# A change to a kernel

A Trainium2 kernel in Tile for eight cores. Each change is traced through the code before it is run; then its result is given, and at the end why.

## The inputs

From the reference program:

~~~python
D_MODEL = 2048
BATCH = 1
SEQ = 512
DEPTH = 1
N_META = 16
GRID_W = 64
Q_BLOCK = 128
HEAD_DIM = 128
MIX_WIDTH = D_MODEL
A_WIDTH = MIX_WIDTH // 2
A_HEADS = A_WIDTH // HEAD_DIM
A_KV_HEADS = 2
A_GROUP = A_HEADS // A_KV_HEADS
B_WIDTH = MIX_WIDTH - A_WIDTH
B_V_DIM = HEAD_DIM
B_QK_DIM = HEAD_DIM // 2
B_HEADS = B_WIDTH // B_V_DIM
ROPE_THETA = 10000.0
NORM_EPS = 1e-6
A_Q_COLS = A_HEADS * HEAD_DIM
A_KV_COLS = A_KV_HEADS * HEAD_DIM
A_GATE_COLS = A_WIDTH
B_QK_COLS = B_HEADS * 2 * B_QK_DIM
B_V_COLS = B_HEADS * B_V_DIM
B_GATE_COLS = B_WIDTH
IN_PROJ_SIZES = (A_Q_COLS, A_KV_COLS, A_KV_COLS, A_GATE_COLS,
                 B_QK_COLS, B_QK_COLS, B_V_COLS, B_GATE_COLS)
IN_PROJ_WIDTH = sum(IN_PROJ_SIZES)
SPLIT_POINTS = tuple(int(c) for c in np.cumsum(IN_PROJ_SIZES)[:-1])
kernel_name = "hybrid_gqa_axial_diffattn_alibi_sandwich"
_drawn_inputs = setup_float32
def setup_float32(seed: int = 0) -> dict:
    key = jax.random.key(0)
    ks = jax.random.split(key, 13)
    f32 = jnp.float32
    return {
        "x": jax.random.normal(ks[0], (BATCH, SEQ, D_MODEL), f32),
        "meta_tokens": jax.random.normal(ks[1], (N_META, D_MODEL), f32),
        "pre_norm_g": 1.0 + 0.02 * jax.random.normal(ks[2], (DEPTH, D_MODEL), f32),
        "w_in": jax.random.normal(ks[3], (DEPTH, D_MODEL, IN_PROJ_WIDTH), f32) * D_MODEL ** -0.5,
        "q_norm_g": 1.0 + 0.02 * jax.random.normal(ks[4], (DEPTH, HEAD_DIM), f32),
        "k_norm_g": 1.0 + 0.02 * jax.random.normal(ks[5], (DEPTH, HEAD_DIM), f32),
        "lambda_q1": 0.1 * jax.random.normal(ks[6], (DEPTH, B_QK_DIM), f32),
        "lambda_k1": 0.1 * jax.random.normal(ks[7], (DEPTH, B_QK_DIM), f32),
        "lambda_q2": 0.1 * jax.random.normal(ks[8], (DEPTH, B_QK_DIM), f32),
        "lambda_k2": 0.1 * jax.random.normal(ks[9], (DEPTH, B_QK_DIM), f32),
        "subln_g": 1.0 + 0.02 * jax.random.normal(ks[10], (DEPTH, B_V_DIM), f32),
        "w_out": jax.random.normal(ks[11], (DEPTH, MIX_WIDTH, D_MODEL), f32) * MIX_WIDTH ** -0.5,
        "post_norm_g": 1.0 + 0.02 * jax.random.normal(ks[12], (DEPTH, D_MODEL), f32),
    }
def setup_float32(seed=0):
    import zlib
    import numpy as np
    out = dict(_drawn_inputs(seed))
    spreads = {}
    factors = {'q_norm_g': 25.986,
     'k_norm_g': 21.807,
     'lambda_q1': 3.014,
     'lambda_k2': 8.0,
     'subln_g': 9.347,
     'post_norm_g': 35.769}
    for name, (base, spread) in spreads.items():
        noise = np.random.default_rng([zlib.crc32(name.encode()), seed]).standard_normal(out[name].shape)
        drawn = base * np.exp(spread * noise) if base else spread * noise
        out[name] = __import__('jax').numpy.asarray(drawn.astype(out[name].dtype))
    for name, factor in factors.items():
        out[name] = (out[name] * factor).astype(out[name].dtype)
    return out
def setup_inputs():
    return {k: jnp.asarray(v).astype(jnp.bfloat16) for k, v in setup_float32(0).items()}
~~~

## The kernel

This version passes the check below.

~~~python
import math
import numpy as np
import concourse.bass as bass
import concourse.tile as tile
from concourse import mybir
from concourse.libnrt import PhysicalAddress, get_dma_mask_from_physical, logical_to_physical_core_id
from concourse.masks import make_identity
BF = mybir.dt.bfloat16
F32 = mybir.dt.float32
ACT = mybir.ActivationFunctionType
ALU = mybir.AluOpType
AX = mybir.AxisListType
G = [list(range(8))]
EPS = 1e-6
D = 2048
KT = 16
NB = 4
TO_ROOT = (3,)
QA, KA, VA, GA, QB, KB, VB, GB = 0, 1024, 1280, 1536, 2560, 3584, 4608, 5632
ORDER = """
kb0:m2 kb1 bias lam1 subs kbm:m1 lamE kTe:A lam2 qb0:m0 kTm vA:A kN qb1 kn qa0:m2 qz:A kR:G S0:s gb0:m0 t00
t10 qa1 e00 e10 S1:s gb1 qs0 t01 qs1 qr0 t11 gb2 e01 rr0 qn0:D e11 rp0:G KX:t1 S2:s qR0:G KXe:A rr1 gb3 t02
t12 qa2:m2 e02 a0 gbE rp1:G qa3 e12 gbM:D a1 gbL QX0:t1 T0:t0 rr2 S3:s gbX Te0:D rp2:G ga0:m1 QXe0:A t03 qs3
qs2 a2 T1:t1 e03 ga1 gbG Te1:A t13 P0:m0 qr1 T2:t1 o20 SA0:s qn1:D or0:A e13 Te2:D N0:m0 qR1:G P1:m2 m0 ga2
nl0 o21 rr3 ea0 rp3:D N1:m0 ga3 a3 nl1 og0 ne1 m1 ne0 T3:t1 ob0 gaE or1:D P2:m0 Te3:D og1 QX1:t0 ea1 gaM:D ob1
P3:m2 rl0 o22 ra0:D sB0 gaL rl1 ra1:D TA0:t1 o23 QXe1:D gaX or3:D SA1:s TAe0:D or2:A og3 gaG N3:m2 og2 PA0:m0
nl3 TA1:t1 ne3 pg0 ob_0:m1 m2 TAe1:A sA0 ob3 m3 ea2 PA1:m0 ob_1:m2 pg1 ea3 rl2 ra2:G N2:m0 oa_0 rl3 nl2 sA1
ra3:D ne2 ob2 TA2:t1 ysq0 TA3:t0 sB1 TAe2:A oa_1 ss0 yp0 TAe3:A PA2:m1 ysq1 PA3:m0 pg2 ss1 ys0 pg3 sA2 ob_2:m1
yp1 yl0 sA3 ys1 yl1 fi0 ob_3:m2 fr0 fi1 fr1 oa_2 oa_3 ysq2 ss2 yp2 ysq3 ss3 yp3 ys2 yl2 fi2 ys3 fr2 yl3 fi3
fr3
"""
def input_shard_spec():
    eight = ("core_a", "core_b", "hbm")
    return {"w_out": (None, None, eight), "post_norm_g": (None, eight), "meta_tokens": (eight, None)}
def rope_tables():
    inv = 10000.0 ** (-np.arange(0, 64, 2, dtype=np.float32) / 64.0)
    t = np.arange(512)
    row = (t // 64).astype(np.float32)[:, None] * inv[None]
    col = (t % 64).astype(np.float32)[:, None] * inv[None]
    ang = np.concatenate([row, col], 1)
    both = np.stack([np.cos(ang), np.sin(ang)], 0).astype(np.float32)
    return both.reshape(2, 4, 128, 64).transpose(2, 0, 1, 3).copy()
def kernel(tc, ins, outs):
    nc = tc.nc
    E = mybir.EngineType
    SYNC = mybir.DependencyInfo(mybir.DependencyClass.Sync, mybir.DependencyReason.DATA)
    def after(a, b):
        tc.add_manual_dep(a.ins, b.ins.name, SYNC, reason="order")
    x = ins["x"][0]
    w = ins["w_in"][0].rearrange("(t p) c -> p t c", p=128)
    w_out = ins["w_out"][0].rearrange("(t p) c -> p t c", p=128)
    out = outs[0][0]
    rope_d = nc.inline_tensor(rope_tables(), name="rope_tab")
    slope_d = nc.inline_tensor(
        (-(2.0 ** -(np.arange(8, dtype=np.float32) + 1.0))).reshape(8, 1).astype(np.float32), name="slope_tab"
    )
    with (
        tc.sbuf_pool(name="c", bufs=1) as cp,
        tc.sbuf_pool(name="wk", bufs=2) as wp,
        tc.sbuf_pool(name="w3", bufs=3) as w3,
        tc.tile_pool(name="tp", bufs=1, space=bass.MemoryType.PSUM) as tpp,
        tc.tile_pool(name="mm", bufs=1, space=bass.MemoryType.PSUM) as mmp,
        tc.tile_pool(name="sp", bufs=1, space=bass.MemoryType.PSUM) as spp,
    ):
        hs = [cp.tile([128, 4, 64], BF, name=f"hs{c}") for c in range(4)]
        hms = cp.tile([128, KT, 2], BF, name="hms")
        hmr = cp.tile([128, 8, KT, 2], BF, name="hmr")
        hc = [cp.tile([128, 4, 512], BF, name=f"hc{c}") for c in range(4)]
        kvm = cp.tile([128, 5, 64], BF, name="kvm")
        kvall = cp.tile([128, 8, 5, 64], BF, name="kvall")
        obs = [cp.tile([128, 2, 128], BF, name=f"obs{b}") for b in range(2)]
        obr = [cp.tile([128, 8, 2, 128], BF, name=f"obr{b}") for b in range(2)]
        oas = [cp.tile([128, 128], BF, name=f"oas{b}") for b in range(NB)]
        oar = [cp.tile([128, 8, 128], BF, name=f"oar{b}") for b in range(NB)]
        sss = [cp.tile([128, 1], F32, name=f"sss{b}") for b in range(NB)]
        ssr = [cp.tile([128, 8, 1], F32, name=f"ssr{b}") for b in range(NB)]
        fs = [cp.tile([128, 256], BF, name=f"fs{b}") for b in range(NB)]
        fr = [cp.tile([128, 8, 256], BF, name=f"fr{b}") for b in range(NB)]
        for b in TO_ROOT:
            nc.vector.memset(fr[b][:], 0.0)
        shared = hc + [hmr, kvall] + obr + oar + ssr + fr
        with (
            tc.manual_schedule(),
            tc.collective(replica_groups=G, shared_outs=[t[:] for t in shared], sems=len(shared) + 1) as cc,
        ):
            kernel_body(nc, tc, cc, ins, after, x, w, w_out, out, rope_d, slope_d, cp, wp, w3, tpp, mmp, spp,
                        hs, hms, hc, hmr, kvm, kvall, obs, obr, oas, oar, sss, ssr, fs, fr)
def kernel_body(nc, tc, cc, ins, after, x, w, w_out, out, rope_d, slope_d, cp, wp, w3, tpp, mmp, spp,
                hs, hms, hc, hmr, kvm, kvall, obs, obr, oas, oar, sss, ssr, fs, fr):
    sem_i = [0]
    local = cc.sems[-1]
    ninc = nc.gpsimd.remote_dma_broadcast_local_sem_inc
    def to_root(dst, src):
        sem = cc.sems[sem_i[0]]
        sem_i[0] += 1
        for arm in tc.SwitchCoreId([mybir.EngineType.Pool], n=128):
            rank = arm.logical % 8
            first = arm.logical - rank
            phys = [logical_to_physical_core_id(first + r, arm.node_id_4) for r in range(8)]
            masks = [get_dma_mask_from_physical(p, phys[0]) for p in phys]
            root = PhysicalAddress.from_phys(phys[0], node_id=arm.node_id_4)
            cc.remote_dma(dst[:, rank], src, remote_sem=sem, pid=root.pnc, routing_id=arm.pa.rid, dma_engine_mask=masks[rank])
            if rank == 0:
                cc.wait_inc(sem, sum(m.bit_count() for m in masks), acquire=[dst])
    def bcast(dst, src, pat):
        sem = cc.sems[sem_i[0]]
        sem_i[0] += 1
        inc = cc.remote_dma_broadcast_einops(dst, src, remote_sem=sem, repeat=pat)
        cc.wait_inc(sem, inc, acquire=[dst])
    nc.scalar.preload_act_table_set("natural_log_exp_and_others")
    wz = cp.tile([128, 512], BF, name="wz")
    nc.vector.memset(wz[:], 0.0)
    def warm(n, cols=512):
        pw = spp.tile([128, 512], F32, name="s")
        for _ in range(n):
            nc.tensor.matmul(pw[:, 0:cols], lhsT=wz[:, 0:128], rhs=wz[:, 0:cols], start=True, stop=True)
    warm(5)
    xs = cp.tile([66, D], BF, name="xs")
    pid = nc.sync.partition_id()
    nc.sync.dma_start(out=xs[0:64, :], in_=x[bass.ds(pid * 64, 64), :])
    nc.scalar.dma_start(out=xs[64:66, :], in_=ins["meta_tokens"][:, :])
    g16 = cp.tile([128, 128], BF, name="g16")
    nc.vector.memset(g16[:], 0.0)
    nc.scalar.dma_start(out=g16[0:16, :], in_=ins["pre_norm_g"][0].rearrange("(t p) -> t p", p=128))
    dpid = nc.vector.partition_id()
    apid = nc.scalar.partition_id()
    wkv = cp.tile([128, KT, 192], BF, name="wkv")
    wq = {n: cp.tile([128, KT, 128], BF, name=f"w{n}") for n in ("kb", "qb", "qa", "gb", "ga")}
    wo = cp.tile([128, KT, 256], BF, name="wo")
    xcol = cp.tile([128, 4, 256], BF, name="xcol")
    kvoff = KA + (pid // 4) * 128 + ((pid // 2) % 2) * 256 + (pid % 2) * 64
    for h in range(2):
        k = slice(8 * h, 8 * h + 8)
        nc.sync.dma_start(out=wkv[:, k, 64:192], in_=w[:, k, bass.ds(VB + pid * 128, 128)])
        nc.sync.dma_start(out=wkv[:, k, 0:64], in_=w[:, k, bass.ds(kvoff, 64)])
    ident = cp.tile([128, 128], BF, name="ident")
    ones = cp.tile([128, 128], BF, name="ones")
    make_identity(nc, ident[:])
    gain = cp.tile([128, 2, 128], BF, name="gain")
    rope = cp.tile([128, 2, 4, 64], F32, name="rope")
    lamv = cp.tile([128, 4, 64], BF, name="lamv")
    subc = cp.tile([128, 1], BF, name="subc")
    slope = cp.tile([128, 1], F32, name="slope")
    pg = cp.tile([128, 256], BF, name="pg")
    mT = cp.tile([128, KT, 128], BF, name="mT")
    nc.gpsimd.memset(mT[:], 0.0)
    nc.gpsimd.memset(ones[:], 1.0)
    epsc = cp.tile([128, 1], F32, name="epsc")
    nc.vector.memset(epsc[:], EPS)
    def rsqrt(dst, src, n):
        t = wp.tile([src.shape[0], src.shape[1]], F32, name="rs_t")
        nc.scalar.activation(t[:], src, ACT.Ln, bias=epsc[0 : src.shape[0], 0:1], scale=1.0 / n)
        nc.scalar.activation(dst, t[:], ACT.Exp, scale=-0.5)
    gT = cp.tile([128, KT], BF, name="gT")
    pt = tpp.tile([128, 128], BF, name="t0")
    nc.tensor.transpose(pt[:], g16[:], ident[:])
    nc.vector.tensor_copy(gT[:], pt[:, 0:KT])
    warm(7)
    ssx = cp.tile([66, 2], F32, name="ssx")
    rx = cp.tile([66, 2], F32, name="rx")
    xq = cp.tile([66, 2, 1024], BF, name="xq")
    nc.scalar.activation(xq[:, 0, :], xs[:, 0:1024], ACT.Square, accum_out=ssx[:, 0:1])
    nc.vector.tensor_tensor_reduce(out=xq[:, 1, :], in0=xs[:, 1024:2048], in1=xs[:, 1024:2048], scale=1.0 / D, scalar=EPS, op0=ALU.mult, op1=ALU.add, accum_out=ssx[:, 1:2])
    nc.scalar.activation(rx[:, 0:1], ssx[:, 0:1], ACT.Ln, bias=ssx[:, 1:2], scale=1.0 / D)
    nc.scalar.activation(rx[:, 1:2], rx[:, 0:1], ACT.Exp, scale=-0.5)
    dh = cp.tile([66, 66], BF, name="dh")
    dl = cp.tile([66, 66], BF, name="dl")
    nc.vector.tensor_scalar(out=dh[:], in0=ident[0:66, 0:66], scalar1=rx[:, 1:2], scalar2=None, op0=ALU.mult)
    nc.vector.scalar_tensor_tensor(out=dl[:], in0=ident[0:66, 0:66], scalar=rx[:, 1:2], in1=dh[:], op0=ALU.mult, op1=ALU.subtract)
    ev = None
    for c in range(4):
        pt = tpp.tile([128, 4, 66], F32, name=f"t{1 - c}") if c < 2 else mmp.tile([128, 4, 66], F32, name=f"m{c - 2}")
        for i in range(4):
            kt = 4 * c + i
            nc.tensor.matmul(pt[:, i, :], lhsT=xs[:, 128 * kt : 128 * kt + 128], rhs=dh[:], start=True, stop=False)
            nc.tensor.matmul(pt[:, i, :], lhsT=xs[:, 128 * kt : 128 * kt + 128], rhs=dl[:], start=False, stop=True)
        ev = nc.vector.tensor_tensor(out=hs[c][:], in0=pt[:, :, 0:64], in1=gT[:, 4 * c : 4 * c + 4].unsqueeze(2).broadcast_to([128, 4, 64]), op=ALU.mult)
        nc.vector.tensor_tensor(out=hms[:, 4 * c : 4 * c + 4, :], in0=pt[:, :, 64:66], in1=gT[:, 4 * c : 4 * c + 4].unsqueeze(2).broadcast_to([128, 4, 2]), op=ALU.mult)
        sem = cc.sems[sem_i[0]]
        sem_i[0] += 1
        inc = 0
        for i in range(4):
            inc += cc.remote_dma_broadcast_einops(hc[c][:, i, :].rearrange("p (r f) -> p r f", r=8), hs[c][:, i, :], remote_sem=sem, repeat="R p f -> S p R f", local_sem=local)
        cc.wait_inc(sem, inc, acquire=[hc[c][:]])
    bcast(hmr[:], hms[:], "R p k f -> S p R k f")
    ld = []
    def load(o, i):
        d = nc.sync.dma_start(out=o, in_=i)
        if len(ld) < 3:
            after(d, ev)
        else:
            after(d, ld[-3])
        ld.append(d)
    load(slope[:], slope_d[bass.ds(pid, 1), 0].partition_broadcast(128))
    load(rope[:], rope_d[:, :, :, :])
    nc.sync.dma_start(out=subc[:], in_=ins["subln_g"][0].rearrange("(p f) -> p f", f=1))
    nc.sync.dma_start(out=pg[:], in_=ins["post_norm_g"][0].partition_broadcast(128))
    for n, o in (("kb", KB), ("qb", QB), ("qa", QA), ("gb", GB), ("ga", GA)):
        for h in range(2):
            k = slice(8 * h, 8 * h + 8)
            load(wq[n][:, k, :], w[:, k, bass.ds(o + pid * 128, 128)])
    for h in range(2):
        load(wo[:, 8 * h : 8 * h + 8, :], w_out[:, 8 * h : 8 * h + 8, :])
    load(xcol[:], x[:, bass.ds(pid * 256, 256)].rearrange("(j p) c -> p j c", p=128))
    nc.gpsimd.dma_start(out=gain[:, 0, :], in_=ins["q_norm_g"][0].partition_broadcast(128))
    nc.gpsimd.dma_start(out=gain[:, 1, :], in_=ins["k_norm_g"][0].partition_broadcast(128))
    for i, n in enumerate(("lambda_q1", "lambda_k1", "lambda_q2", "lambda_k2")):
        nc.gpsimd.dma_start(out=lamv[:, i, :], in_=ins[n][0].partition_broadcast(128))
    dist = cp.tile([128, 912], F32, name="dist")
    biasT = cp.tile([128, 912], F32, name="biasT")
    nc.gpsimd.iota(dist[:], pattern=[[-1, 912]], base=400, channel_multiplier=1, allow_small_or_imprecise_dtypes=True)
    nc.gpsimd.tensor_scalar(out=dist[:], in0=dist[:], scalar1=slope[:, 0:1], scalar2=0.0, op0=ALU.mult, op1=ALU.add)
    cg = cp.tile([128, 2, 4, 128], F32, name="cg")
    sg = cp.tile([128, 2, 4, 128], F32, name="sg")
    gq = cp.tile([128, 2, 128], F32, name="gq")
    gn = cp.tile([128, 2, 128], F32, name="gn")
    sc = (1.0 / math.sqrt(128.0), 1.0)
    for i in range(2):
        nc.gpsimd.tensor_scalar(out=gq[:, i, :], in0=gain[:, i, :], scalar1=sc[i], scalar2=0.0, op0=ALU.mult, op1=ALU.add)
        nc.gpsimd.tensor_scalar(out=gn[:, i, :], in0=gain[:, i, :], scalar1=-sc[i], scalar2=0.0, op0=ALU.mult, op1=ALU.add)
    vB = cp.tile([128, 5, 128], BF, name="vB")
    warm(4, 256)
    kv = spp.tile([128, 3, 512], F32, name="s")
    kvo = [kv[:, j // 2, 192 * (j % 2) : 192 * (j % 2) + 192] for j in range(5)]
    for c in range(4):
        for j in range(4):
            for i in range(4):
                kt = 4 * c + i
                nc.tensor.matmul(kvo[j], lhsT=hc[c][:, i, 128 * j : 128 * j + 128], rhs=wkv[:, kt, :], start=kt == 0 and j % 2 == 0, stop=kt == KT - 1, skip_group_check=True)
    nc.vector.tensor_copy(mT[:, :, 0:16].rearrange("p k (r t) -> p r k t", r=8), hmr[:])
    for i in range(2):
        for a in range(2):
            for b in range(2):
                o = slice(64 * a + 32 * b, 64 * a + 32 * b + 32)
                p = slice(64 * a + 32 * (1 - b), 64 * a + 32 * (1 - b) + 32)
                t = slice(32 * a, 32 * a + 32)
                nc.vector.tensor_tensor(out=cg[:, i, :, o], in0=rope[:, 0, :, t], in1=gq[:, i, o].unsqueeze(1).broadcast_to([128, 4, 32]), op=ALU.mult)
                g_ = gn if b == 0 else gq
                nc.vector.tensor_tensor(out=sg[:, i, :, o], in0=rope[:, 1, :, t], in1=g_[:, i, p].unsqueeze(1).broadcast_to([128, 4, 32]), op=ALU.mult)
    for kt in range(KT):
        nc.tensor.matmul(kvo[4], lhsT=mT[:, kt, :], rhs=wkv[:, kt, :], start=kt == 0, stop=kt == KT - 1, skip_group_check=True)
    for j in range(5):
        nc.scalar.activation(kvm[:, j, :], kvo[j][:, 0:64], ACT.Copy)
    bcast(kvall[:], kvm[:], "R p j f -> S p R j f")
    cc.wait_inc(local, 16 * ninc, acquire_for_writing=[t[:] for t in hs], block_collective=True)
    for j in range(5):
        nc.scalar.activation(vB[:, j, :], kvo[j][:, 64:192], ACT.Copy)
    task = {}
    def step(f):
        task[f.__name__] = f
        return f
    def steps(names, f):
        for i, n in enumerate(names):
            task[n] = lambda *args, i=i: f(i, *args)
    eng = {"D": nc.vector, "G": nc.gpsimd}
    def rope_apply(on, dst, src, which, j0):
        e = eng[on]
        n = src.shape[1]
        u = wp.tile([128, 4, 128], F32, name="ru")
        v = wp.tile([128, 4, 128], F32, name="rv")
        e.tensor_tensor(out=u[:, 0:n], in0=src, in1=cg[:, which, j0 : j0 + n], op=ALU.mult)
        s4 = src.rearrange("p j (a b c) -> p (j a) b c", a=2, b=2)
        v4 = v[:, 0:n].rearrange("p j (a b c) -> p (j a) b c", a=2, b=2)
        g4 = sg[:, which, j0 : j0 + n].rearrange("p j (a b c) -> p (j a) b c", a=2, b=2)
        for i in range(2):
            e.tensor_tensor(out=v4[:, :, i, :], in0=s4[:, :, 1 - i, :], in1=g4[:, :, i, :], op=ALU.mult)
        e.tensor_tensor(out=dst, in0=u[:, 0:n], in1=v[:, 0:n], op=ALU.add)
    def copy(on, dst, src):
        if on == "A":
            nc.scalar.activation(dst, src, ACT.Copy)
        else:
            eng[on].tensor_copy(dst, src)
    pst = {}
    def channels(n, kts):
        for kt in kts:
            nc.tensor.matmul(pst[n][:], lhsT=wq[n][:, kt, :], rhs=hc[kt // 4][:, kt % 4, :], start=kt == 0, stop=kt == KT - 1)
    kT = cp.tile([128, 528], BF, name="kT")
    dots = cp.tile([128, 2], F32, name="dots")
    lamj = cp.tile([128, 2, 64], F32, name="lamj")
    elam = cp.tile([128, 2], F32, name="elam")
    nlam = cp.tile([128, 1], F32, name="nlam")
    subs = cp.tile([128, 1], F32, name="subs")
    kTm2 = cp.tile([128, 16], BF, name="kTm2")
    nc.gpsimd.memset(kTm2[0:64, :], 0.0)
    @step
    def kb0(m):
        pst["kb"] = mmp.tile([128, 512], F32, name=m)
        channels("kb", range(8))
    @step
    def kb1():
        channels("kb", range(8, KT))
    @step
    def kbm(m):
        pm = pst["kbm"] = mmp.tile([128, 16], F32, name=m)
        for kt in range(KT):
            nc.tensor.matmul(pm[:], lhsT=wq["kb"][:, kt, :], rhs=mT[:, kt, 0:16], start=kt == 0, stop=kt == KT - 1)
    @step
    def kTe(on):
        copy(on, kT[:, 16:528], pst["kb"][:])
    @step
    def kTm():
        nc.vector.tensor_copy(kT[0:64, 0:16], pst["kbm"][0:64, :])
        nc.vector.tensor_copy(kTm2[64:128, :], pst["kbm"][64:128, :])
    @step
    def bias():
        nc.vector.scalar_tensor_tensor(out=biasT[:], in0=dist[:], scalar=-1.0, in1=dist[:], op0=ALU.mult, op1=ALU.min)
    @step
    def lam1():
        for i in range(2):
            nc.vector.tensor_tensor_reduce(out=lamj[:, i, :], in0=lamv[:, 2 * i, :], in1=lamv[:, 2 * i + 1, :], scale=1.0, scalar=0.0, op0=ALU.mult, op1=ALU.add, accum_out=dots[:, i : i + 1])
    @step
    def lamE():
        nc.scalar.activation(elam[:], dots[:], ACT.Exp)
    @step
    def lam2():
        nc.vector.scalar_tensor_tensor(out=nlam[:], in0=elam[:, 1:2], scalar=-0.2, in1=elam[:, 0:1], op0=ALU.add, op1=ALU.subtract)
    def subs_():
        nc.vector.tensor_scalar(out=subs[:], in0=subc[:], scalar1=0.8, scalar2=None, op0=ALU.mult)
    task["subs"] = subs_
    qT = cp.tile([128, 512], BF, name="qT")
    @step
    def qb0(m):
        pst["qb"] = mmp.tile([128, 512], F32, name=m)
        channels("qb", range(8))
    @step
    def qb1():
        channels("qb", range(8, KT))
    @step
    def qz(on):
        if on == "A":
            nc.scalar.activation(qT[:], pst["qb"][:], ACT.Copy, scale=0.125)
        else:
            nc.vector.tensor_scalar(out=qT[:], in0=pst["qb"][:], scalar1=0.125, scalar2=None, op0=ALU.mult)
    kaT = cp.tile([128, 528], BF, name="kaT")
    vA = cp.tile([128, 5, 128], BF, name="vA")
    kss = cp.tile([128, 5], F32, name="kss")
    krr = cp.tile([128, 5], F32, name="krr")
    kn = cp.tile([128, 5, 128], F32, name="kn")
    kr = cp.tile([128, 5, 128], BF, name="kr")
    gpid = nc.gpsimd.partition_id() if "vA:G" in ORDER else None
    def va_prep(on):
        g4 = ((gpid if on == "G" else apid) // 4) * 4
        for i in range(2):
            copy(on, vA[:, :, 64 * i : 64 * i + 64], kvall[:, bass.ds(g4 + 2 + i, 1), :, :].rearrange("p o j f -> p (o j) f"))
    def ka_norm():
        g4 = (apid // 4) * 4
        for j in range(5):
            ksq = wp.tile([128, 2, 64], F32, name="ksq")
            nc.scalar.activation(ksq[:], kvall[:, bass.ds(g4, 2), j, :], ACT.Square, accum_out=kss[:, j : j + 1])
        rsqrt(krr[:], kss[:], 128.0)
    def ka_mul():
        d4 = (dpid // 4) * 4
        for i in range(2):
            nc.vector.tensor_tensor(
                out=kn[:, :, 64 * i : 64 * i + 64],
                in0=kvall[:, bass.ds(d4 + i, 1), :, :].rearrange("p o j f -> p (o j) f"),
                in1=krr[:].unsqueeze(2).broadcast_to([128, 5, 64]),
                op=ALU.mult,
            )
    def ka_rope(on):
        rope_apply(on, kr[:, 0:4, :], kn[:, 0:4, :], 1, 0)
        eng[on].tensor_tensor(out=kr[:, 4, :], in0=kn[:, 4, :], in1=gq[:, 1, :], op=ALU.mult)
    @step
    def KX(t):
        pt = pst["KX"] = tpp.tile([128, 5, 128], BF, name=t)
        for j in range(5):
            nc.tensor.transpose(pt[:, j, :], kr[:, j, :], ident[:])
    @step
    def KXe(on):
        pt = pst["KX"]
        copy(on, kaT[:, 16:528].rearrange("p (j t) -> p j t", j=4), pt[:, 0:4, :])
        copy(on, kaT[:, 0:16], pt[:, 4, 0:16])
    task.update(vA=va_prep, kN=ka_norm, kn=ka_mul, kR=ka_rope)
    qaT = cp.tile([128, 512], BF, name="qaT")
    qss = cp.tile([128, 4], F32, name="qss")
    qrr = cp.tile([128, 4], F32, name="qrr")
    qn = cp.tile([128, 4, 128], F32, name="qn")
    qr = cp.tile([128, 4, 128], BF, name="qr")
    def qa_pass(j, m=None):
        if j % 2 == 0:
            pst["qa", j // 2] = mmp.tile([128, 2, 128], F32, name=m)
        for kt in range(KT):
            nc.tensor.matmul(pst["qa", j // 2][:, j % 2, :], lhsT=hc[kt // 4][:, kt % 4, 128 * j : 128 * j + 128], rhs=wq["qa"][:, kt, :], start=kt == 0, stop=kt == KT - 1)
    def qa_sq(j):
        qsq = wp.tile([128, 128], F32, name="qsq")
        nc.scalar.activation(qsq[:], pst["qa", j // 2][:, j % 2, :], ACT.Square, accum_out=qss[:, j : j + 1])
    steps(["qa0", "qa1", "qa2", "qa3"], qa_pass)
    steps(["qs0", "qs1", "qs2", "qs3"], qa_sq)
    def qa_rsqrt(h):
        rsqrt(qrr[:, 2 * h : 2 * h + 2], qss[:, 2 * h : 2 * h + 2], 128.0)
    def qa_norm(h, on):
        j = slice(2 * h, 2 * h + 2)
        if on == "A":
            for i in range(2):
                nc.scalar.activation(qn[:, 2 * h + i, :], pst["qa", h][:, i, :], ACT.Copy, scale=qrr[:, 2 * h + i : 2 * h + i + 1])
            return
        nc.vector.tensor_tensor(out=qn[:, j], in0=pst["qa", h][:], in1=qrr[:, j].unsqueeze(2).broadcast_to([128, 2, 128]), op=ALU.mult)
    def qa_rope(h, on):
        j = slice(2 * h, 2 * h + 2)
        rope_apply(on, qr[:, j], qn[:, j], 0, 2 * h)
    def qa_xpose(h, t):
        pt = pst["QX", h] = tpp.tile([128, 2, 128], BF, name=t)
        for j in range(2):
            nc.tensor.transpose(pt[:, j, :], qr[:, 2 * h + j, :], ident[:])
    def qa_evac(h, on):
        copy(on, qaT[:, 256 * h : 256 * h + 256].rearrange("p (j t) -> p j t", j=2), pst["QX", h][:])
    steps(["qr0", "qr1"], qa_rsqrt)
    steps(["qn0", "qn1"], qa_norm)
    steps(["qR0", "qR1"], qa_rope)
    steps(["QX0", "QX1"], qa_xpose)
    steps(["QXe0", "QXe1"], qa_evac)
    gate = {n: cp.tile([128, 512], BF, name=f"gate_{n}") for n in ("gb", "ga")}
    ge = {n: cp.tile([128, 512], F32, name=f"ge_{n}") for n in ("gb", "ga")}
    def gate_tasks(n):
        e = ge[n]
        def piece(i, m=None):
            if i == 0:
                pst[n] = mmp.tile([128, 512], F32, name=m)
            channels(n, range(4 * i, 4 * i + 4))
        def last():
            if n == "gb":
                nc.vector.scalar_tensor_tensor(out=gate[n][:], in0=pst[n][:], scalar=subs[:, 0:1], in1=e[:], op0=ALU.mult, op1=ALU.mult)
            else:
                nc.vector.tensor_tensor(out=gate[n][:], in0=pst[n][:], in1=e[:], op=ALU.mult)
        steps([f"{n}{i}" for i in range(4)], piece)
        task[n + "E"] = lambda: nc.scalar.activation(e[:], pst[n][:], ACT.Exp, scale=-1.0)
        task[n + "M"] = lambda on: eng[on].tensor_scalar(out=e[:], in0=e[:], scalar1=1.0e30, scalar2=1.0, op0=ALU.min, op1=ALU.add)
        task[n + "L"] = lambda: nc.scalar.activation(e[:], e[:], ACT.Ln)
        task[n + "X"] = lambda: nc.scalar.activation(e[:], e[:], ACT.Exp, scale=-1.0)
        task[n + "G"] = last
    gate_tasks("gb")
    gate_tasks("ga")
    def xp(t, a):
        pt = tpp.tile([128, 5, 128], BF, name=t)
        nc.tensor.transpose(pt[:, 4, :], a[:, 0:128], ident[:])
        for i in range(4):
            nc.tensor.transpose(pt[:, i, :], a[:, 16 + 128 * i : 144 + 128 * i], ident[:])
        return pt
    def pv(m, aT, v):
        po = mmp.tile([128, 128], F32, name=m)
        for t in range(5):
            nc.tensor.matmul(po[:], lhsT=v[:, t, :], rhs=aT[:, t, :], start=t == 0, stop=t == 4)
        return po
    def score(s, q0, k0, q1, k1, q, km):
        nc.tensor.matmul(s[:, 1008:1024], lhsT=q, rhs=km[:], start=True, stop=True, skip_group_check=True)
        nc.tensor.matmul(s[:, 0:512], lhsT=q0, rhs=k0[:, 0:512], start=True, stop=True)
        nc.tensor.matmul(s[:, 1024:1536], lhsT=q1, rhs=k1[:, 16:528], start=True, stop=True)
        nc.tensor.matmul(s[:, 512:528], lhsT=q0, rhs=k0[:, 512:528], start=True, stop=True, skip_group_check=True)
    def blk(b):
        return slice(128 * b, 128 * b + 128)
    def b_block(b):
        st = {}
        def scores(s):
            st["s"] = spp.tile([128, 1536], F32, name="s")
            score(st["s"], qT[0:64, blk(b)], kT[0:64], qT[64:128, blk(b)], kT[64:128], qT[:, blk(b)], kTm2)
            st["nm"] = w3.tile([128, 2], F32, name="nm")
            st["l"] = w3.tile([128, 2], F32, name="l")
            st["sb"] = [wp.tile([128, 528], F32, name=f"sb{i}") for i in range(2)]
        def biased(i):
            nc.vector.tensor_tensor_reduce(out=st["sb"][i][:], in0=st["s"][:, 1008 * i : 1008 * i + 528], in1=biasT[:, 384 - 128 * b : 912 - 128 * b], scale=-1.0, scalar=3.0e38, op0=ALU.add, op1=ALU.min, accum_out=st["nm"][:, i : i + 1])
        def expo(i):
            st["p", i] = w3.tile([128, 528], BF, name=f"p{i}")
            nc.scalar.activation(st["p", i][:], st["sb"][i][:], ACT.Exp, bias=st["nm"][:, i : i + 1], scale=-1.0, accum_out=st["l"][:, i : i + 1])
        def recips():
            st["rl"] = w3.tile([128, 2], F32, name="rl")
            st["c2"] = w3.tile([128, 1], F32, name="c2")
            nc.vector.reciprocal(st["rl"][:], st["l"][:])
            nc.vector.tensor_scalar(out=st["c2"][:], in0=st["rl"][:, 1:2], scalar1=nlam[:, 0:1], scalar2=None, op0=ALU.mult)
        def weights(on):
            eng[on].tensor_scalar(out=st["p", 0][:], in0=st["p", 0][:], scalar1=st["rl"][:, 0:1], scalar2=0.0, op0=ALU.mult, op1=ALU.add)
        def combine():
            st["a"] = w3.tile([128, 528], BF, name="a")
            nc.vector.scalar_tensor_tensor(out=st["a"][:], in0=st["p", 1][:], scalar=st["c2"][:, 0:1], in1=st["p", 0][:], op0=ALU.mult, op1=ALU.add)
        def xpose(t):
            st["pt"] = xp(t, st["a"])
        def xevac(on):
            st["aT"] = w3.tile([128, 5, 128], BF, name="aT")
            copy(on, st["aT"][:], st["pt"][:])
        def values(m):
            st["po"] = pv(m, st["aT"], vB)
        o2 = cp.tile([128, 128], BF, name=f"o2{b}")
        oraw = cp.tile([128, 128], F32, name=f"oraw{b}")
        lno = cp.tile([128, 128], F32, name=f"lno{b}")
        def sumsq(m):
            st["pss"] = mmp.tile([128, 128], F32, name=m)
            nc.tensor.matmul(st["pss"][:], lhsT=ones[:], rhs=o2[:], start=True, stop=True)
        B = str(b)
        task["S" + B] = scores
        task["t0" + B] = lambda: biased(0)
        task["t1" + B] = lambda: biased(1)
        task["e0" + B] = lambda: expo(0)
        task["e1" + B] = lambda: expo(1)
        task["rr" + B] = recips
        task["rp" + B] = weights
        task["a" + B] = combine
        task["T" + B] = xpose
        task["Te" + B] = xevac
        task["P" + B] = values
        task["o2" + B] = lambda: nc.scalar.activation(o2[:], st["po"][:], ACT.Square)
        task["or" + B] = lambda on: copy(on, oraw[:], st["po"][:])
        task["N" + B] = sumsq
        task["nl" + B] = lambda: nc.scalar.activation(lno[:], st["pss"][:], ACT.Ln, bias=epsc[:, 0:1], scale=1.0 / 128.0)
        task["ne" + B] = lambda: nc.scalar.activation(lno[:], lno[:], ACT.Exp, scale=-0.5)
        task["og" + B] = lambda: nc.gpsimd.tensor_tensor(out=oraw[:], in0=oraw[:], in1=gate["gb"][:, blk(b)], op=ALU.mult)
        task["ob" + B] = lambda: nc.gpsimd.tensor_tensor(out=obs[b // 2][:, b % 2, :], in0=oraw[:], in1=lno[:], op=ALU.mult)
    for b in range(NB):
        b_block(b)
    steps(["sB0", "sB1"], lambda h: bcast(obr[h][:], obs[h][:], "R p h q -> S p R h q"))
    sas = {}
    def a_scores(h, s):
        sas[h] = spp.tile([128, 1536], F32, name="s")
        q1 = qaT[:, blk(2 * h + 1)]
        score(sas[h], qaT[:, blk(2 * h)], kaT, q1, kaT, q1, kaT[:, 0:16])
    steps(["SA0", "SA1"], a_scores)
    def a_block(b):
        st = {}
        def src():
            return sas[b // 2][:, 1008 * (b % 2) : 1008 * (b % 2) + 528]
        def rowmax():
            st["nm"] = w3.tile([128, 1], F32, name="nma")
            nc.vector.tensor_reduce(out=st["nm"][:], in_=src(), axis=AX.X, op=ALU.max, negate=True)
        def expo():
            st["l"] = w3.tile([128, 1], F32, name="la")
            st["p"] = w3.tile([128, 528], BF, name="pa")
            nc.scalar.activation(st["p"][:], src(), ACT.Exp, bias=st["nm"][:, 0:1], accum_out=st["l"][:])
        def recip():
            st["rl"] = w3.tile([128, 1], F32, name="rla")
            nc.vector.reciprocal(st["rl"][:], st["l"][:])
        def weights(on):
            eng[on].tensor_scalar(out=st["p"][:], in0=st["p"][:], scalar1=st["rl"][:, 0:1], scalar2=0.0, op0=ALU.mult, op1=ALU.add)
        def xpose(t):
            st["pt"] = xp(t, st["p"])
        def xevac(on):
            st["aT"] = w3.tile([128, 5, 128], BF, name="aT")
            copy(on, st["aT"][:], st["pt"][:])
        def values(m):
            st["po"] = pv(m, st["aT"], vA)
        B = str(b)
        task["m" + B] = rowmax
        task["ea" + B] = expo
        task["rl" + B] = recip
        task["ra" + B] = weights
        task["TA" + B] = xpose
        task["TAe" + B] = xevac
        task["PA" + B] = values
        task["pg" + B] = lambda: nc.vector.tensor_tensor(out=oas[b][:], in0=st["po"][:], in1=gate["ga"][:, blk(b)], op=ALU.mult)
        task["sA" + B] = lambda: bcast(oar[b][:], oas[b][:], "R p q -> S p R q")
    for b in range(NB):
        a_block(b)
    def out_block(b):
        st = {}
        def heads_b(m):
            st["py"] = mmp.tile([128, 256], F32, name=m)[:]
            for r in range(8):
                nc.tensor.matmul(st["py"], lhsT=obr[b // 2][:, r, b % 2, :], rhs=wo[:, 8 + r, :], start=r == 0, stop=False, skip_group_check=True)
        def heads_a():
            for r in range(8):
                nc.tensor.matmul(st["py"], lhsT=oar[b][:, r, :], rhs=wo[:, r, :], start=False, stop=r == 7, skip_group_check=True)
        def sumsq():
            ysq = wp.tile([128, 256], F32, name="ysq")
            nc.scalar.activation(ysq[:], st["py"], ACT.Square, accum_out=sss[b][:])
        yp = cp.tile([128, 256], F32, name=f"yp{b}")
        yss = cp.tile([128, 1], F32, name=f"yss{b}")
        yr = cp.tile([128, 1], F32, name=f"yr{b}")
        def store():
            if b in TO_ROOT:
                to_root(fr[b][:], fs[b][:])
            else:
                bcast(fr[b][:], fs[b][:], "R p f -> S p R f")
            nc.sync.dma_start(out=out[blk(b), :], in_=fr[b][:].rearrange("p r f -> p (r f)"))
        B = str(b)
        task["ob_" + B] = heads_b
        task["oa_" + B] = heads_a
        task["ysq" + B] = sumsq
        task["yp" + B] = lambda: nc.vector.tensor_tensor(out=yp[:], in0=st["py"], in1=pg[:], op=ALU.mult)
        task["ss" + B] = lambda: bcast(ssr[b][:], sss[b][:], "R p f -> S p R f")
        task["ys" + B] = lambda: nc.vector.tensor_reduce(out=yss[:], in_=ssr[b][:, :, 0], axis=AX.X, op=ALU.add)
        task["yl" + B] = lambda: rsqrt(yr[:], yss[:], float(D))
        task["fi" + B] = lambda: nc.vector.scalar_tensor_tensor(out=fs[b][:], in0=yp[:], scalar=yr[:, 0:1], in1=xcol[:, b, :], op0=ALU.mult, op1=ALU.add)
        task["fr" + B] = store
    for b in range(NB):
        out_block(b)
    for word in ORDER.split():
        name, *args = word.split(":")
        task[name](*args)
~~~

## The check

Each version is built for the chip and then run in the instruction-level simulator with its race detector on. The run must end, and the outputs must be finite and agree with the reference within bounds. A version can fail by a data race, a semaphore race, a deadlock, NaN or inf, wrong values, a read of memory that it has not written, or a refusal by the build. The simulator fills memory that was never written with NaN and refuses most reads of bytes that still belong to an earlier tile. Tile gives a tile its slot at its first write; tiles of one tag take their slots in the order in which the code first writes them, while other ready work may be reordered; a deadlock over slots is found when the kernel is built.

## Change 1, to the kernel above

~~~diff
--- before.py
+++ after.py
@@ -15,18 +15,18 @@
 D = 2048
 KT = 16
 NB = 4
-TO_ROOT = (3,)
+TO_ROOT = (0, 1, 2, 3,)
 QA, KA, VA, GA, QB, KB, VB, GB = 0, 1024, 1280, 1536, 2560, 3584, 4608, 5632
 ORDER = """
-kb0:m2 kb1 bias lam1 subs kbm:m1 lamE kTe:A lam2 qb0:m0 kTm vA:A kN qb1 kn qa0:m2 qz:A kR:G S0:s gb0:m0 t00
-t10 qa1 e00 e10 S1:s gb1 qs0 t01 qs1 qr0 t11 gb2 e01 rr0 qn0:D e11 rp0:G KX:t1 S2:s qR0:G KXe:A rr1 gb3 t02
-t12 qa2:m2 e02 a0 gbE rp1:G qa3 e12 gbM:D a1 gbL QX0:t1 T0:t0 rr2 S3:s gbX Te0:D rp2:G ga0:m1 QXe0:A t03 qs3
-qs2 a2 T1:t1 e03 ga1 gbG Te1:A t13 P0:m0 qr1 T2:t1 o20 SA0:s qn1:D or0:A e13 Te2:D N0:m0 qR1:G P1:m2 m0 ga2
-nl0 o21 rr3 ea0 rp3:D N1:m0 ga3 a3 nl1 og0 ne1 m1 ne0 T3:t1 ob0 gaE or1:D P2:m0 Te3:D og1 QX1:t0 ea1 gaM:D ob1
-P3:m2 rl0 o22 ra0:D sB0 gaL rl1 ra1:D TA0:t1 o23 QXe1:D gaX or3:D SA1:s TAe0:D or2:A og3 gaG N3:m2 og2 PA0:m0
-nl3 TA1:t1 ne3 pg0 ob_0:m1 m2 TAe1:A sA0 ob3 m3 ea2 PA1:m0 ob_1:m2 pg1 ea3 rl2 ra2:G N2:m0 oa_0 rl3 nl2 sA1
-ra3:D ne2 ob2 TA2:t1 ysq0 TA3:t0 sB1 TAe2:A oa_1 ss0 yp0 TAe3:A PA2:m1 ysq1 PA3:m0 pg2 ss1 ys0 pg3 sA2 ob_2:m1
-yp1 yl0 sA3 ys1 yl1 fi0 ob_3:m2 fr0 fi1 fr1 oa_2 oa_3 ysq2 ss2 yp2 ysq3 ss3 yp3 ys2 yl2 fi2 ys3 fr2 yl3 fi3
+kb0:m2 kb1 bias lam1 subs kbm:m1 lamE kTe:A lam2 qb0:m0 kTm vA:A kN qb1 kn qa0:m2 qz:A kR:G S0:s qa1 t00 t10
+gb0:m0 e00 qs0 qs1 S1:s e10 gb1 t01 qr0 t11 gb2 e01 rr0 e11 qn0:D rp0:G KX:t1 S2:s qR0:G KXe:A rr1 gb3 t02 t12
+qa2:m2 e02 a0 gbE rp1:G QX0:t1 qa3 e12 gbM:D a1 gbL T0:t0 rr2 S3:s gbX Te0:D rp2:G ga0:m1 qs3 t03 QXe0:A qs2
+a2 T1:t1 e03 ga1 gbG Te1:A t13 P0:m0 qr1 T2:t1 o20 SA0:s qn1:D or0:A e13 Te2:D N0:m0 qR1:G P1:m2 m0 ga2 nl0
+o21 rr3 ea0 rp3:D N1:m0 ga3 a3 nl1 og0 ne1 m1 ne0 T3:t1 ob0 gaE or1:D P2:m0 Te3:D og1 QX1:t0 ea1 gaM:D ob1
+P3:m2 rl0 ra0:D gaL sB0 rl1 ra1:D TA0:t1 o22 o23 QXe1:D gaX or3:D SA1:s TAe0:D or2:A og3 N3:m2 gaG TA1:t0 og2
+nl3 PA0:m0 TAe1:A m2 ob_0:m2 ne3 m3 ea2 ob3 PA1:m1 pg0 pg1 ea3 sA0 ob_1:m0 rl2 ra2:G rl3 N2:m1 sA1 ra3:D
+TA2:t0 nl2 oa_0 ne2 TAe2:D ob2 sB1 oa_1 ysq0 ss0 yp0 PA2:m1 ysq1 TA3:t0 pg2 ss1 yp1 sA2 ob_2:m2 ys0 TAe3:D yl0
+ys1 yl1 PA3:m0 fi0 oa_2 pg3 fr0 fi1 sA3 fr1 ob_3:m0 ysq2 ss2 yp2 oa_3 ys2 yl2 ysq3 fi2 ss3 yp3 fr2 ys3 yl3 fi3
 fr3
 """
 def input_shard_spec():
@@ -75,13 +75,11 @@
         sss = [cp.tile([128, 1], F32, name=f"sss{b}") for b in range(NB)]
         ssr = [cp.tile([128, 8, 1], F32, name=f"ssr{b}") for b in range(NB)]
         fs = [cp.tile([128, 256], BF, name=f"fs{b}") for b in range(NB)]
-        fr = [cp.tile([128, 8, 256], BF, name=f"fr{b}") for b in range(NB)]
-        for b in TO_ROOT:
-            nc.vector.memset(fr[b][:], 0.0)
-        shared = hc + [hmr, kvall] + obr + oar + ssr + fr
+        fr = [hc[b][:].rearrange("p (r h) f -> p (r h f)", h=1).rearrange("p (r f) -> p r f", r=8) for b in range(NB)]
+        shared = hc + [hmr, kvall] + obr + oar + ssr
         with (
             tc.manual_schedule(),
-            tc.collective(replica_groups=G, shared_outs=[t[:] for t in shared], sems=len(shared) + 1) as cc,
+            tc.collective(replica_groups=G, shared_outs=[t[:] for t in shared], sems=len(shared) + 5) as cc,
         ):
             kernel_body(nc, tc, cc, ins, after, x, w, w_out, out, rope_d, slope_d, cp, wp, w3, tpp, mmp, spp,
                         hs, hms, hc, hmr, kvm, kvall, obs, obr, oas, oar, sss, ssr, fs, fr)
@@ -564,10 +562,10 @@
         yr = cp.tile([128, 1], F32, name=f"yr{b}")
         def store():
             if b in TO_ROOT:
-                to_root(fr[b][:], fs[b][:])
+                to_root(fr[b], fs[b][:])
             else:
-                bcast(fr[b][:], fs[b][:], "R p f -> S p R f")
-            nc.sync.dma_start(out=out[blk(b), :], in_=fr[b][:].rearrange("p r f -> p (r f)"))
+                bcast(fr[b], fs[b][:], "R p f -> S p R f")
+            nc.sync.dma_start(out=out[blk(b), :], in_=fr[b].rearrange("p r f -> p (r f)"))
         B = str(b)
         task["ob_" + B] = heads_b
         task["oa_" + B] = heads_a
~~~

### Trace

1. The diff, hunk by hunk.
 - `TO_ROOT` grows from (3,) to all four blocks.
 - `ORDER` is permuted; the tags of TA1, ob_0, PA1, ob_1, N2, TA2, PA2, TA3, PA3 and others change. The same 3 `m`, 2 `t` and one `s` tags serve.
 - The `fr` tiles and their memset go; `fr[b]` becomes a view of `hc[b]`, and `shared` loses four entries. `sems` becomes `len(shared) + 5`.
 - `store` passes `fr[b]` as an AP, without `[:]`.

2. Shape of the view. `hc[b]` is [128, 4, 512] bf16, 4096 B per partition. "p (r h) f -> p (r h f)" with h=1 gives r=4 and [128, 2048]; the second rearrange with r=8 gives [128, 8, 256]. Steps are contiguous, so both merges are legal. `dst[:, rank]` is 256 elements, equal to `fs[b]`. `fr[b].rearrange("p r f -> p (r f)")` gives 2048 columns, the width of `out`.

3. Semaphores. `shared` is 4 + 2 + 2 + 4 + 4 = 16, plus 5 gives 21. Consumers of `sem_i`: hc 4, hmr 1, kvall 1, sB 2, sA 4, ss 4, fr 4 = 20, indices 0 to 19. `local = cc.sems[-1]` is index 20. Nothing is shared, and every core traces the same order, so the indices agree.

4. Uninitialised bytes. The memset covered the non-root cores' `out` DMA. Now that DMA reads `hc[b]`, which was fully received by the first broadcast (4 slices of 512 columns) and acquired. It is finite and written. Non-root output is therefore not the answer; that was already so for block 3, whose non-root data was zeros in the passing code, so the compared result is the root's. On the root all eight 256-column slots of each block arrive.

5. Can a remote core overwrite the root's `hc[0]` while the root's TensorE still reads it? Readers of `hc` are `kv`, `channels` and `qa_pass`; the last are qa3 (line 3) and ga3 (line 5 of `ORDER`). A sender's `fr0` reads `fs[0]`, written by fi0, which needs yl0, ys0, and the acquire of `ssr[0]`, which counts all eight senders, the root included. The root's ss0 sends `sss[0]`, written by ysq0 after oa_0. In `ORDER` oa_0 is on line 8, after ga3 on TensorE's queue, and the Trainium skill's TensorE page states that matmuls start and complete in program order. So ga3 completed before oa_0, ysq0, the root's ss0, and any sender's fr0. The same chain through ss1, ss2 and ss3 protects `hc[1]` to `hc[3]`.

6. Do the first-broadcast writes into `hc` collide with the second? The root acquired `hc[c]` by `cc.wait_inc(sem, inc, acquire=[hc[c][:]])` before kv read it, and ss0 follows that. The chain of step 5 covers it.

7. Does the root's Pool wait inside `to_root` block something that others need? fr0 now precedes sA3, fr1 and the later sends. The root's arm waits for eight fr0 sends. Each sender's fr0 needs fi0, whose inputs are ss0 (line 8); VectorE's earlier work ys1 needs ss1, also line 8. Both were issued by the root before its fr0. No sender's fr0 needs sA3. After fr0 the root issues fi1's send, where all senders' fr1 rely on ss1 only, then sA3. In the order, sA3 stands between fr0 and fr1; oa_3 needs it and comes later, as do ss2 and ss3. fr2 needs ss2, issued before fr2 everywhere. There is no cycle.

8. PSUM tags, previous reader before next first write.
 - `m2`: kb (kTe), qa0/qa1 (qs0, qs1, qn0), qa2/qa3 (qs3, qs2, qn1), P1 (o21, or1), P3 (o23, or3), N3 (nl3), ob_0 (ysq0, yp0), ob_2. Each reader precedes its successor; ob_2 stands after yp0.
 - `m0`: qb (qz), gb (gbE, gbG), P0 (o20, or0), N0 (nl0), N1 (nl1), P2 (o22, or2), PA0 (pg0), ob_1 (ysq1, yp1), PA3 (pg3), ob_3. All hold; yp1 is on line 8 and PA3 on line 9.
 - `m1`: kbm (kTm), ga (gaE, gaG), PA1 (pg1), N2 (nl2), PA2 (pg2). nl2 precedes PA2.
 - `t1`: KX (KXe), QX0 (QXe0), T1 (Te1), T2 (Te2), T3 (Te3), TA0. `t0`: T0 (Te0), QX1 (QXe1), TA1 (TAe1), TA2 (TAe2), TA3. All hold.
 - `s`: t00 t10 before S1, t01 t11 before S2, t02 t12 before S3, t03 t13 before SA0, and m0 m1 ea0 ea1 before SA1.

9. SBUF rotations. `sb` has two slots: t02 follows e00 and e10, t03 follows e01. `p0` and `p1` have three: e03 follows rp0 and a0. `aT` runs Te0..Te3, TAe0..TAe3: Te3 follows P0, TAe0 follows P1, TAe1 follows P2, TAe2 follows P3, TAe3 follows PA0. `pa` number four, ea3, follows ra0 and TA0; `rla` number four, rl3, follows ra0. No slot waits on a later instruction.

10. Data before use in the new order. qr0 follows qs0 and qs1; QX0 follows qR0; SA0 follows QXe0; SA1 follows QXe1; sB0 follows ob0 and ob1; sB1 follows ob2 and ob3; ob3 follows og3 and ne3; N2 follows o22; oa_0 to oa_3 follow sA0 to sA3; ob_2 follows sB1. pg0 follows gaG. qs3 before qs2 is harmless, since qr1 follows both.

11. Accumulation state. The ob_0 group (start at r=0) stays open in m2 until oa_0; nothing else writes m2 between. ob_1 in m0 is open until oa_1, with only m1 and t tags written between. ob_2 (m2) and ob_3 (m0) likewise. No other group clears their bits.

12. Semaphores within `to_root`: one per block, expected sum of mask bit counts, as the printed loop sends. How `cc` treats a second use of a shared output is not printed; `hc[b]` remains in `shared`, so the destination is a registered one.

13. Weighing. Slots, semaphore indices and data order all close. The riskiest access is the remote write of `fs[b]` into the root's `hc[b]`; it is ordered by the root's own ss broadcast, behind oa_b and thus behind ga3. The forecast is a pass, with residual doubt on the collective layer's handling of the reused destination.

Verdict before the run: it passes the check (chance of passing: 80 in 100).

### Result

The version passed the check.

## Why change 1 passed

A near version read memory that it had not written, or went out of bounds:

~~~text
concourse.bass_interp.WorkerFailure: Worker process crashed during simulation: 2 (exit code 1), 3 (exit code 1), 4 (exit code 1), 5 (exit code 1), 6 (exit code 1), 7 (exit code 1), 8 (exit code 1)
Worker 2 raised RuntimeError: Attempt to read data for sbuf tensor fr0_148 (id: 42) accessed memory that's uninitialized
(The other workers' errors are in this exception's `raised`, and on stderr.)
~~~

From that version to this one:

~~~diff
--- before.py
+++ after.py
@@ -76,9 +76,9 @@
         ssr = [cp.tile([128, 8, 1], F32, name=f"ssr{b}") for b in range(NB)]
         fs = [cp.tile([128, 256], BF, name=f"fs{b}") for b in range(NB)]
-        fr = [cp.tile([128, 8, 256], BF, name=f"fr{b}") for b in range(NB)]
-        shared = hc + [hmr, kvall] + obr + oar + ssr + fr
+        fr = [hc[b][:].rearrange("p (r h) f -> p (r h f)", h=1).rearrange("p (r f) -> p r f", r=8) for b in range(NB)]
+        shared = hc + [hmr, kvall] + obr + oar + ssr
         with (
             tc.manual_schedule(),
-            tc.collective(replica_groups=G, shared_outs=[t[:] for t in shared], sems=len(shared) + 1) as cc,
+            tc.collective(replica_groups=G, shared_outs=[t[:] for t in shared], sems=len(shared) + 5) as cc,
         ):
             kernel_body(nc, tc, cc, ins, after, x, w, w_out, out, rope_d, slope_d, cp, wp, w3, tpp, mmp, spp,
@@ -563,8 +563,8 @@
         def store():
             if b in TO_ROOT:
-                to_root(fr[b][:], fs[b][:])
+                to_root(fr[b], fs[b][:])
             else:
-                bcast(fr[b][:], fs[b][:], "R p f -> S p R f")
-            nc.sync.dma_start(out=out[blk(b), :], in_=fr[b][:].rearrange("p r f -> p (r f)"))
+                bcast(fr[b], fs[b][:], "R p f -> S p R f")
+            nc.sync.dma_start(out=out[blk(b), :], in_=fr[b].rearrange("p r f -> p (r f)"))
         B = str(b)
         task["ob_" + B] = heads_b
~~~

The easiest place to break was the output DMA on the seven non-root cores. In `to_root` every core sends to `phys[0]` only, and the count is announced only under `if rank == 0:`, so elsewhere nothing lands in `fr[b]`, yet `nc.sync.dma_start(out=out[blk(b), :], in_=fr[b].rearrange("p r f -> p (r f)"))` still reads it. The line that keeps it right is `fr = [hc[b][:].rearrange(...)...]`: those bytes were filled by the first broadcast, four 512-column slices, with `acquire=[hc[c][:]]`.

The near version had its own `fr` tiles and no memset. Workers 2 to 8 crashed, and worker 2's message names `fr0_148` as uninitialized. The listed crashes omit one worker, which fits the root, the only receiver. The rule, that in the simulator a `dma_start` may not read SBUF bytes that nothing has written, comes from the check and the message.

The alias brings one new risk: a peer's push into the root's `hc[b]` while TensorE reads it. The root's `ga3` precedes `oa_0`, matmuls complete in program order by the Trainium skill's TensorE page, and `ysq0`, the root's `ss0` and the acquire of `ssr[0]` on every sender follow; later blocks have the same chain. The run passed with the race detector on.

On a chip. No chip run of this version is shown, and a pass in the simulator leaves that open.

The trace in hindsight. The forecast was right. Step 4 decided the near version's fault, step 5 the alias; both hold, as do step 2's shapes and step 3's count: 16 + 5 = 21 semaphores, 20 used, `local` at index 20.

Step 7 is false where it says "The root's arm waits for eight fr0 sends": `cc.wait_inc` executes nothing by default, and later accesses to `fr[b]`, here the output DMA, wait for the count. On the seven other cores the join of the arms pads the semaphore up to that count, so their DMA goes on with nothing received. Step 7 is also false in "After fr0 the root issues fi1's send, where all senders' fr1 rely on ss1 only, then sA3": `fi1` sends nothing, and `sA3` is issued before `fr1`, as the step itself says in the next sentence. Its conclusion of no cycle stands.

Step 8 holds: its tags match `ORDER`. Step 1 is false where it lists PA2, TA3 and PA3 among the changed tags: they keep `m1`, `t0` and `m0`. Step 11 is false in "with only m1 and t tags written between": `oa_0` writes `m2` between `ob_1` and `oa_1`, and `PA3` writes `m0` between `ob_2` and `oa_2`. These are other banks than the open group's, so its conclusion stands.

Step 12's doubt, reuse of a registered output, is settled by the pass; it rested on unprinted lines.

To carry over. When a receive buffer's initialising memset is removed, list every core that reads the buffer and find what wrote it there; if it is aliased onto an older buffer, trace each remote sender back to the receiver's last read of the old contents.
